# A change to a kernel

A Trainium2 kernel in raw Bass. Each change is traced through the code before it is run; then its result is given, and at the end why.

## The inputs

From the reference program:

~~~python
D_MODEL = 1024
BATCH = 1
SEQ = 512
DEPTH = 1
MIX_WIDTH = D_MODEL
POOL_WIDTH = D_MODEL // 4
POOL_WINDOWS = (2, 4, 8, 16)
POOL_GROUP = POOL_WIDTH // len(POOL_WINDOWS)
HEAD_DIM = 64
ATTN_WIDTH = MIX_WIDTH - POOL_WIDTH
N_HEADS = ATTN_WIDTH // HEAD_DIM
DILATED_CONFIGS = ((128, 1), (512, 4), (2048, 16))
BLOCK = 128
ROPE_THETA = 10000.0
IN_WIDTH = POOL_WIDTH + 3 * ATTN_WIDTH
_FF_RAW = -(-8 * D_MODEL // 3)
D_FF = ((_FF_RAW + 255) // 256) * 256
EPS = 1e-6
CHUNK = 64
Q_BLOCK = 128
H_DIFF = 4
H_FOX = 6
H_CHUNK = 6
N_PREV_CHUNKS = 8
REL_CLIP = 128
D_FF_2 = 2816
CONV_WIDTH = 3
PLE_DIM = 256
NEG_INF = -1e30
W_DIFF = H_DIFF * HEAD_DIM
W_FOX = H_FOX * HEAD_DIM
W_CHUNK = H_CHUNK * HEAD_DIM
MIX_WIDTH_2 = W_DIFF + W_FOX + W_CHUNK
IN_SIZES = (W_DIFF,) * 5 + (W_FOX,) * 3 + (H_FOX,) + (W_CHUNK,) * 3
IN_COLS = sum(IN_SIZES)
IN_SPLITS = tuple(int(c) for c in np.cumsum(IN_SIZES)[:-1])
_drawn_inputs = setup_inputs
def setup_inputs(seed=0):
    out = dict(first_inputs(seed))
    for name, value in second_inputs(seed + 1).items():
        if name != "x":
            out[name + "_2"] = value
    return out
def setup_inputs(seed=0):
    import zlib
    import numpy as np
    out = dict(_drawn_inputs(seed))
    spreads = {}
    factors = {'qk_gain_2': 3.888,
     'lam_params_2': 8.0,
     'subln_gain_2': 5.3,
     'rel_bias_2': 8.0,
     'conv_b_2': 6.306,
     'ln_ple_2': 38.568,
     'ln_ffn_2': 3.699}
    for name, (base, spread) in spreads.items():
        noise = np.random.default_rng([zlib.crc32(name.encode()), seed]).standard_normal(out[name].shape)
        drawn = base * np.exp(spread * noise) if base else spread * noise
        out[name] = __import__('jax').numpy.asarray(drawn.astype(out[name].dtype))
    for name, factor in factors.items():
        out[name] = (out[name] * factor).astype(out[name].dtype)
    return out
~~~

## The kernel

This version passes the check below. Parts that the changes do not touch are left out, as marked.

~~~python
from contextlib import ExitStack
import numpy as np
import concourse.bass as bass
from concourse import mybir
P = 128
S = 512
T = S // P
D = 1024
KB = D // P
FF = 2816
MT = FF // P
HD = 64
EPS = 1e-6
CW = 256
RB = 2
CHUNK = KB * CW
# ... lines 17 to 27 left out
FOX_GATE = FOX + 3 * 384
CHK = FOX_GATE + 6
DIFF_SCALE = 1.0 - 0.2
LAM_INIT = 0.2
NORMED = ("diff_qk", "fox_qk", "chk_qk")
TURNED = ("q", "k") + NORMED
def interleave(main, filler):
    out, done = [], 0
    for n, step in enumerate(main):
        out.append(step)
        want = len(filler) * (n + 1) // len(main)
        out += filler[done:want]
        done = want
    return out + filler[done:]
def attention_steps(units, after):
    out = []
    for n in range(max([len(units) + 3] + [m + 4 for m in after])):
        if 0 <= n - 2 < len(units):
            out.append(("T", units[n - 2]))
        if n < len(units):
            out.append(("S", units[n]))
        if 0 <= n - 3 < len(units):
# ... lines 50 to 96 stand in the diff
    chunks, steps = [], []
# ... lines 98 to 108 stand in the diff
        after[8 * h + 7].append(("combine", h))
        after[8 * h + 8].append(("combine_scale", h))
# ... lines 111 to 127 stand in the diff
        self.of, self.n = {}, dict(base)
        for s in steps:
            self.of[s] = dict(self.n)
            kind = s[0]
            if kind in ("proj", "poolproj", "poolmix"):
                self.n["product"] += 1
                self.n["bank"] += 1
            elif kind in ("qkT", "mixT", "decay"):
                self.n["turn"] += 1
            elif kind == "S":
                self.n["unit"] += 1
            elif kind == "out":
                self.n["product"] += 1
def two_blocks_kernel(nc, A, out):
    chunks1, steps1 = block1_plan()
    chunks2, steps2 = block2_plan()
    n1 = Counts(steps1, dict(product=0, bank=0, turn=0, unit=0))
    N_OUT, N_DOWN, N_UP = D // (RB * P), MT // RB, 2 * (MT // 2)
    C_OUT1 = len(chunks1)
    C_UP1 = C_OUT1 + N_OUT
    C_DOWN1 = C_UP1 + N_UP
    C_MIX2 = C_DOWN1 + N_DOWN
    C_OUT2 = C_MIX2 + len(chunks2)
    C_UP2 = C_OUT2 + N_OUT
    C_DOWN2 = C_UP2 + N_UP
    C_PP = C_DOWN2 + N_DOWN
    C_GATE = C_PP + 1
    C_END = C_GATE + D // CW
    G_OUT1 = n1.n["product"] - T
    G_UP1 = G_OUT1 + T * N_OUT
    G_DOWN1 = G_UP1 + 2 * N_UP
    G_MIX2 = G_DOWN1 + T * N_DOWN
    n2 = Counts(steps2, {**n1.n, "product": G_MIX2})
    G_OUT2 = n2.n["product"] - T
    G_UP2 = G_OUT2 + T * N_OUT
    G_DOWN2 = G_UP2 + 2 * N_UP
    G_PP = G_DOWN2 + T * N_DOWN
# ... lines 165 to 168 left out
    for b, (cnt, steps, chunks, c0, norm) in enumerate(((n1, steps1, chunks1, 0, 0), (n2, steps2, chunks2, C_MIX2, 2))):
        m = Mixer()
        m.b, m.cnt, m.steps, m.chunks, m.c0, m.norm = b, cnt, steps, chunks, c0, norm
        m.c_out, m.st0 = ((C_OUT1, 0), (C_OUT2, N_OUT + N_DOWN))[b]
        m.unit = {s[1]: cnt.of[s]["unit"] for s in steps if s[0] == "S"}
        m.consumed, m.rows, m.last_turn = {}, {}, {}
        for s in steps:
            if s[0] in ("proj", "poolproj"):
                m.consumed[s[1]] = cnt.of[s]["product"] + 1
                if chunks[s[1]][0] in TURNED:
                    m.rows[s[1], s[2]] = len(m.rows)
            if s[0] == "qkT":
                m.last_turn[s[1], s[2]] = cnt.of[s]["turn"] + 1
        m.turn_of_rows = [m.last_turn[k] for k in m.rows]
        mixers.append(m)
    with ExitStack() as ctx:
# ... lines 185 to 200 left out
        scratch = sb("scratch", [P, 2, CW])
        squares = sb("squares", [P, CW])
# ... lines 203 to 219 left out
        decay = sb("decay", [P, 2, T, 6])
# ... lines 221 to 225 left out
        ps = ctx.enter_context(nc.psum_tensor("ps", [P, 8, 512], F32))
# ... lines 227 to 241 left out
        sig = at("sig", 16, [P, 2, CW])
# ... lines 243 to 245 left out
        mixT = at("mixT", 0, [P, KB, S])
        qk1 = at("qk1", 16, [P, 2, 4, S])
        v1 = at("v1", 32, [P, 2, T, CW])
# ... lines 249 to 284 left out
        products_done = sem("products_done")
# ... lines 286 to 298 left out
        bank_read = sem("bank_read")
# ... lines 300 to 303 left out
        slot_read = sem("slot_read")
# ... lines 305 to 310 left out
        o_done = sem("o_done")
# ... lines 312 to 317 left out
        decay_ln = sem("decay_ln")
# ... lines 319 to 379 left out
        def over_chunks(eng, n, chunk, start=0):
            pairs = max(0, (n - 1 - start) // 2)
            if pairs > 1:
                with eng.Fori(0, pairs) as i:
                    for s in range(2):
                        chunk(2 * i + (start + s), start + s, False)
            else:
                pairs = 0
            for j in range(start + 2 * pairs, n):
                chunk(j, j, j == n - 1)
        block = ctx.enter_context(nc.Block())
        @block.sync
        def _(sp):
            def load(c, slot, src, rows=False, first=False):
# ... lines 394 to 396 left out
                sp.dma_start(dst, src).then_inc(raw_in[slot], 16)
            def cols(w, col):
                return w.rearrange("(k p) n -> p k n", p=P)[:, :, bass.ds(col, CW)]
            def rows(w):
# ... lines 401 to 413 left out
            def const(dst, src, **kw):
                sp.dma_start(dst, src, **kw).then_inc(const_in, 16)
# ... lines 416 to 447 left out
            load(C_PP, C_PP % 2, rows(A["w_ple_proj_2"][0])[0], rows=True)
            for j in range(D // CW):
                load(C_GATE + j, (C_GATE + j) % 2, cols(A["w_ple_gate_2"][0], CW * j))
            o = out[0].rearrange("(t p) n -> t p n", p=P)
            for j in range(D // CW):
                for t in range(T):
                    sp.wait_ge(final_done, T * j + t + 1)
                    sp.dma_start(o[t, :, CW * j:CW * j + CW], x[:, t, CW * j:CW * j + CW]).then_inc(out_in_dram, 16)
            sp.wait_ge(out_in_dram, 16 * T * (D // CW))
        @block.gpsimd
        def _(pool):
# ... lines 459 to 488 left out
            def mixer(mx):
                m_end = False
                for s in mx.steps:
                    kind = s[0]
                    if kind == "sum":
                        r = mx.rows[s[1], s[2]]
                        pool.wait_ge(ss_done, r + 1)
                        rstd(qk_rs[:, r % 2, :], qk_ss[:, r % 2, :], 4, HD).then_inc(rs_done, 1)
                    if kind == "proj" and mx.b == 1 and mx.chunks[s[1]][0] == "chk_v2" and s[2] == 0:
                        pool.wait_ge(biased, mx.unit[7, T - 1] + 1)
                        pool.dma_start(table[:, :, :], A["rel_table"]).then_inc(bias_in, 16)
                    if kind == "proj" and mx.b == 1 and mx.chunks[s[1]][0] == "chk_v" and s[2] == 0:
# ... lines 501 to 505 left out
                    if kind == "poolproj":
                        window_means(s[2], mx.cnt.of[s]["bank"] + 1)
            def window_means(m, copied):
                u, d, a, b = pool_u[:, m, :], pool_d[:, m, :], pool_a, pool_b
                pool.wait_ge(bank_read, copied)
                def widen(dst, src, sh):
                    link(pool.tensor_copy(dst[:, 0:sh], src[:, 0:sh]))
                    link(pool.tensor_tensor(dst[:, sh:S], src[:, sh:S], src[:, 0:S - sh], ALU.add))
# ... lines 514 to 518 left out
                for half, src in ((0, a), (1, b)):
                    lo = HD * half
                    win = 2 << (2 * m + half)
                    link(pool.tensor_scalar(d[lo:lo + HD], src[lo:lo + HD, :], 1.0 / win, None, ALU.mult))
                    link(pool.tensor_tensor(d[lo:lo + HD, 0:16], src[lo:lo + HD, 0:16],
                                            pool_inv[lo:lo + HD, m, :], ALU.mult))
# ... lines 525 to 554 left out
            pool.wait_ge(products_done, G_OUT2 + T)
# ... lines 556 to 564 left out
        def _(act):
            def split_hi(c, slot, quarter, free):
                if quarter == 0:
                    act.wait_ge(raw_in[slot], 8 * c + (16 - 8 * slot))
                    if free is not None:
                        act.wait_ge(products_done, free)
                q = slice(QUARTER * quarter, QUARTER * quarter + QUARTER)
                act.activation(w_hi[:, slot, q], w_raw[:, slot, q], ACT.Copy).then_inc(hi_done, 1)
            def norm(b, post, g_y, between=None):
# ... lines 574 to 579 left out
                for s in range(T + 2):
                    if s < T and post:
                        n = T * (b - 1) + s
                        act.wait_ge(products_done, g_y + s + 1)
# ... lines 584 to 601 left out
            def mixer(mx):
                for s in mx.steps:
                    kind, of = s[0], mx.cnt.of[s]
                    if kind in ("proj", "poolproj"):
                        c = mx.c0 + s[1] + 1
                        free = mx.consumed[s[1] - 1] if s[1] else (G_MIX2 if mx.b else None)
                        for q in ([s[2]] if kind == "proj" else [2 * s[2], 2 * s[2] + 1]):
                            split_hi(c, c % 2, q, free)
                    if kind == "proj" and mx.b == 1 and (s[1], s[2]) in mx.rows:
                        r = mx.rows[s[1], s[2]]
                        act.wait_ge(products_done, of["product"] + 1)
                        if r >= 2:
                            act.wait_ge(ss_done, r - 1)
                        act.activation(scratch[:, r % 2, :], ps[:, of["bank"] % 2, 0:CW], ACT.Square)\
# ... lines 616 to 618 left out
                        prob = (prob1, prob2)[mx.b][:, u % 3, 0:kn]
                        act.wait_ge(biased, u + 1)
                        act.activation(prob, prob, ACT.Exp, bias=neg_max[:, u % 8:u % 8 + 1], scale=-1.0,
                                       accum_out=den[:, u % 8:u % 8 + 1]).then_inc(exp_done, 1)
                    if kind == "T":
                        u, kn = mx.unit[s[1]], P * (s[1][1] + 1)
                        act.wait_ge(prob_turned, u + 1)
                        if u >= 2:
# ... lines 627 to 632 stand in the diff
                        else:
                            act.wait_ge(slot_read, mx.cnt.of["mixT", 1]["turn"] + 1)
                            act.wait_ge(pv_done, mx.unit[13, T - 1] + 1)
                        act.activation(out_hi[:, :, :], mixT[:, 0:RB, :], ACT.Copy).then_inc(st_hi_done, 1)
                    if kind == "decay_abs":
                        act.wait_ge(decay_in, 1)
                        act.activation(decay[:, 1, :, :], decay[:, 1, :, :], ACT.Exp).then_inc(decay_exp, 1)
# ... lines 640 to 648 stand in the diff
                    for t in range(T):
                        slot = (c0 + jslot + 1) % 2
# ... lines 651 to 657 stand in the diff
                def pair(i, first=False, last=False):
                    if last:
                        first_rows_hi()
                    for m in range(2):
                        for q in (2 * m, 2 * m + 1):
                            split_hi(2 * i + (c0 + 1), (c0 + 1) % 2, q, 4 * i + g0)
                        act.wait_ge(products_done, 4 * i + (g0 + m + 1))
                        if not first:
                            act.wait_ge(hid_done, 2 * i + (m - 1))
                        act.activation(act_gate[:, m, :], ps[:, m, :], ACT.Silu).then_inc(gate_silu, 1)
                    for q in range(4):
                        split_hi(2 * i + (c0 + 2), c0 % 2, q, 4 * i + (g0 + 2))
                pair(0, first=True)
                with act.Fori(1, N_UP // 2 - 1) as i:
                    pair(i)
                pair(N_UP // 2 - 1, last=True)
            def conv_swiglu(c0, g0, hid0):
                def tap(dst, m, src, col, sem_):
                    act.activation(dst[:, m, :], src, ACT.Identity, bias=conv_cols[:, 3, bass.ds(col, 1)],
                                   scale=conv_cols[:, 2, bass.ds(col, 1)]).then_inc(sem_, 1)
                def pair(i, first=False, last=False):
                    if last:
                        first_rows_hi()
                    for q in range(4):
                        split_hi(2 * i + (c0 + 1), (c0 + 1) % 2, q, 4 * i + g0)
                    if first:
# ... lines 684 to 686 left out
                    for m in range(2):
                        act.wait_ge(products_done, 4 * i + (g0 + m + 1))
                        if not first:
                            act.wait_ge(hid_done, 2 * i + (hid0 + m - 1))
                        tap(act_gate, m, ps[:, m, :], 2 * i + m, gate_tap)
                    for q in range(4):
                        split_hi(2 * i + (c0 + 2), c0 % 2, q, 4 * i + (g0 + 2))
# ... lines 694 to 696 left out
                    for m in range(2):
                        act.wait_ge(products_done, 4 * i + (g0 + m + 3))
                        tap(act_val, m, ps[:, 2 + m, :], 2 * i + (MT + m), val_tap)
                pair(0, first=True)
                with act.Fori(1, N_UP // 2 - 1) as i:
                    pair(i)
                pair(N_UP // 2 - 1, last=True)
            def first_weights(s):
                if s == 2:
                    for q in range(4):
                        split_hi(0, 0, q, None)
# ... lines 708 to 714 stand in the diff
            swiglu(C_UP1, G_UP1)
            row_products(hid, N_DOWN, C_DOWN1, G_DOWN1, N_OUT, [(hid_done, MT)])
# ... lines 717 to 723 stand in the diff
            act.wait_ge(products_done, G_PP - T)
            act.activation(st_hi[:, 1, :, :], pT[:, :, :], ACT.Copy).then_inc(st_hi_done, 1)
            def gate_weights(s):
                if 1 <= s <= T:
                    split_hi(C_GATE, C_GATE % 2, s - 1, G_PP)
            norm(4, False, G_PP - T, gate_weights)
            for t in range(T):
                act.wait_ge(products_done, G_PP + t + 1)
                act.activation(pp[:, t, :], ps[:, 2 * t:2 * t + 2, :].rearrange("p a n -> p (a n)"), ACT.Copy)\
                    .then_inc(pp_done, 1)
            for j in range(D // CW):
                for t in range(T):
                    n = T * j + t
                    if j + 1 < D // CW:
                        split_hi(C_GATE + j + 1, (C_GATE + j + 1) % 2, t, G_GATE + T * j)
                    act.wait_ge(products_done, G_GATE + n + 1)
                    if n >= 2:
                        act.wait_ge(final_done, n - 1)
                    act.activation(sig[:, n % 2, :], ps[:, n % 8, 0:CW], ACT.Sigmoid).then_inc(sig_done, 1)
        @block.vector
        def _(dve):
# ... lines 745 to 749 left out
            def split_lo(c, slot, quarter):
                dve.wait_ge(hi_done, 4 * c + (quarter + 1))
                q = slice(QUARTER * quarter, QUARTER * quarter + QUARTER)
                dve.tensor_tensor(w_lo[:, slot, q], w_raw[:, slot, q], w_hi[:, slot, q].bitcast(F32), ALU.subtract).then_inc(lo_done, 1)
            def norm(b, post, g_y, between=None):
                for s in range(T + 2):
# ... lines 756 to 766 left out
                    if s < T and b >= 3:
                        dve.wait_ge(products_done, g_y + s + 1)
# ... lines 769 to 789 left out
            EARLY = (("rows", 0, 0), ("rows", 0, 1))
# ... lines 791 to 795 left out
            def sum_squares(mx, s):
                r = mx.rows[s[1], s[2]]
# ... lines 798 to 801 left out
            def rows_of_projection(mx, s):
                kind, of = mx.chunks[s[1]][0], mx.cnt.of["proj", s[1], s[2]]
                t, bank = s[2], ps[:, of["bank"] % 2, :]
                dve.wait_ge(products_done, of["product"] + 1)
                if (s[1], s[2]) in mx.rows:
                    r = mx.rows[s[1], s[2]]
# ... lines 808 to 811 left out
                if kind in ("q", "k"):
                    w = heads4(work1[:, r % 2, 0:CW])
                    sw = heads4(scratch[:, r % 2, :])
                    src = heads4(bank[:, 0:CW])
                    half = HD // 2
                    dve.tensor_tensor(w, src, rope_cos[:, t:t + 1, :].to_broadcast([P, 4, HD]), ALU.mult)
                    dve.tensor_tensor(sw[:, :, 0:half], src[:, :, half:HD],
                                      rope_sin[:, t:t + 1, 0:half].to_broadcast([P, 4, half]), ALU.mult)
                    link(dve.tensor_tensor(sw[:, :, half:HD], src[:, :, 0:half],
                                           rope_sin[:, t:t + 1, half:HD].to_broadcast([P, 4, half]), ALU.mult))
                    dve.tensor_tensor(w, w, sw, ALU.add).then_inc(bank_read, 1)
                elif kind == "v":
                    dve.tensor_copy(v1[:, s[1] // 3 % 2, t, :], bank[:, 0:CW]).then_inc(bank_read, 1)
                elif kind == "chk_v":
                    dve.tensor_copy(va[:, t, 0:P], bank[:, 0:P]).then_inc(bank_read, 1)
                elif kind == "diff_v":
                    dve.tensor_copy(va[:, t, 0:CW], bank[:, 0:CW]).then_inc(bank_read, 1)
                elif kind == "fox_v":
                    dve.tensor_copy(vx[:, t, 0:CW], bank[:, 0:CW]).then_inc(bank_read, 1)
                elif kind == "chk_v2":
                    dve.tensor_copy(va[:, t, P:384], bank[:, 0:CW]).then_inc(bank_read, 1)
                elif kind == "fox_vg":
                    dve.tensor_tensor(decay[:, 0, t, :], bank[:, P:P + 6], gate_bias[:, :], ALU.add)
                    dve.tensor_copy(vx[:, t, CW:384], bank[:, 0:P]).then_inc(bank_read, 1)
                else:
                    if kind == "fox_qk":
                        w = work2[:, r % 2, :].rearrange("p (h d) -> p h d", d=HD + 2)
                        for j in range(2):
                            which, h = mx.chunks[s[1]][2][2 * j]
# ... lines 841 to 843 left out
                    else:
                        w = heads4(work2[:, r % 2, 0:CW])
                    dve.wait_ge(rs_done, r + 1)
                    dve.tensor_tensor(w, heads4(bank[:, 0:CW]),
                                      qk_rs[:, r % 2, :].rearrange("p (h o) -> p h o", o=1).to_broadcast([P, 4, HD]),
                                      ALU.mult).then_inc(bank_read, 1)
            def read_turned(mx, s, of):
                turn = ps[:, 7, :].rearrange("p (j n) -> p j n", n=P)
                dve.wait_ge(turned, of["turn"] + 1)
                if s[0] == "mixT":
                    if mx.b == 1 and s[1] < 2:
                        dve.tensor_scalar(mixT[:, s[1], :], ps[:, 7, :], gcol[:, 6:7], None, ALU.mult)\
                            .then_inc(slot_read, 1)
                    else:
                        dve.tensor_copy(mixT[:, s[1], :], ps[:, 7, :]).then_inc(slot_read, 1)
                    return
                chunk, tok = mx.chunks[s[1]], slice(P * s[2], P * s[2] + P)
                if chunk[0] in ("q", "k"):
                    first = 0 if chunk[0] == "q" else 2
                    dve.tensor_scalar(qk1[:, s[1] // 3 % 2, first:first + 2, tok], turn[:, 0:2, :],
                                      0.125 if first == 0 else 1.0, None, ALU.mult).then_inc(slot_read, 1)
                elif chunk[0] == "diff_qk":
                    g = 0 if chunk[2] < 4 else 1
                    dve.tensor_scalar(qa[:, chunk[2]:chunk[2] + 2, tok], turn[:, 0:2, :],
                                      gcol[:, g:g + 1], None, ALU.mult).then_inc(slot_read, 1)
                elif chunk[0] == "chk_qk":
                    for j in range(2):
                        which, h = chunk[2][2 * j]
                        tile, g = (h // 2, 4) if which == "q" else (3 + h // 2, 5)
                        ins = dve.tensor_scalar(qa[:, tile, tok], turn[:, j, :], gcol[:, g:g + 1], None, ALU.mult)
                    ins.then_inc(slot_read, 1)
                else:
                    for j in range(2):
                        which, h = chunk[2][2 * j]
                        tile, g = (h, 0) if which == "q" else (6 + h, 1)
                        ins = dve.tensor_scalar(fx[:, tile:tile + 2, tok], turn[0:HD + 2, 2 * j:2 * j + 2, :],
                                                fcol[:, g:g + 1], None, ALU.mult)
                    ins.then_inc(slot_read, 1)
            z_gate, e_gate = decay[:, 0, :, :], decay[:, 1, :, :]
            def decay_abs(mx):
                gates = max(mx.cnt.of[s]["bank"] for s in mx.steps if s[0] == "proj" and mx.chunks[s[1]][0] == "fox_vg")
                dve.wait_ge(bank_read, gates + 1)
                dve.scalar_tensor_tensor(out=e_gate, in0=z_gate, scalar=-1.0, in1=z_gate, op0=ALU.mult, op1=ALU.min)\
                    .then_inc(decay_in, 1)
            def decay_rows(of):
                dve.wait_ge(decay_ln, 1)
                dve.scalar_tensor_tensor(out=z_gate, in0=z_gate, scalar=0.0, in1=e_gate, op0=ALU.min, op1=ALU.subtract)\
                    .then_inc(decay_log, 1)
                dve.wait_ge(turned, of["turn"] + 1)
                f = ps[:, 7, 0:6 * T].rearrange("p (t h) -> p t h", t=T)
                dve.tensor_copy(augq[:, :, :, 0], f)
                dve.tensor_scalar(augk[:, :, :, 1], f, -1.0, None, ALU.mult).then_inc(slot_read, 1)
                dve.wait_ge(slot_read, of["turn"] + 1)
# ... lines 897 to 912 left out
            def mixer(mx):
                prob, otok = (prob1, prob2)[mx.b], (otok1, otok2)[mx.b]
                for s in mx.steps:
                    kind, of = s[0], mx.cnt.of[s]
                    if kind in ("proj", "poolproj"):
                        c = mx.c0 + s[1] + 1
                        for q in ([s[2]] if kind == "proj" else [2 * s[2], 2 * s[2] + 1]):
                            split_lo(c, c % 2, q)
                    if kind == "rows" and s not in EARLY:
                        rows_of_projection(mx, s)
                    elif kind == "sum":
                        sum_squares(mx, s)
                    elif kind == "poolproj":
                        dve.wait_ge(products_done, of["product"] + 1)
                        dve.tensor_copy(pool_u[:, s[2], :], ps[:, of["bank"] % 2, :]).then_inc(bank_read, 1)
                    elif kind == "poolmix":
                        dve.wait_ge(products_done, of["product"] + 1)
                        dve.tensor_scalar(mixT[:, s[1], :], ps[:, of["bank"] % 2, :], pool_gain[:, s[1]:s[1] + 1],
# ... lines 931 to 936 stand in the diff
                            .then_inc(st_lo_done, 1)
                    elif kind == "decay_abs":
                        decay_abs(mx)
                    elif kind == "decay_ln":
                        dve.wait_ge(decay_exp, 1)
                        dve.tensor_scalar(e_gate, e_gate, 1.0, None, ALU.add).then_inc(decay_sum, 1)
                    elif kind == "decay":
                        decay_rows(of)
                    elif kind == "combine":
                        combine(mx, s[1])
                    elif kind == "combine_scale":
                        combine_scale(s[1])
                    elif kind == "S":
# ... lines 950 to 962 left out
                    elif kind == "T":
# ... lines 964 to 966 left out
                    elif kind == "PV":
                        (m, t), u = s[1], mx.unit[s[1]]
                        dve.wait_ge(dve_chain, recips[u])
                        dve.wait_ge(pv_done, u + 1)
                        o = ps[:, 6, 0:HD]
                        dve.tensor_scalar(otok[:, m // 2 % 2, t, HD * (m % 2):HD * (m % 2) + HD], o,
                                          rden[:, u % 8:u % 8 + 1], None, ALU.mult).then_inc(o_done, 1)
            recips = []
            def link_later(ins):
# ... lines 976 to 982 stand in the diff
                                      st_hi[:, slot, :, :].bitcast(F32), ALU.subtract).then_inc(st_lo_done, 1)
                def chunk(j, jslot, last):
                    for t in range(T):
# ... lines 986 to 992 stand in the diff
                    .then_inc(st_lo_done, 1)
            def swiglu(c0, g0, st0):
                def pair(i, last=False):
                    if last:
                        first_rows_lo(st0)
                    for q in range(4):
                        split_lo(2 * i + (c0 + 1), (c0 + 1) % 2, q)
                    for q in range(4):
                        split_lo(2 * i + (c0 + 2), c0 % 2, q)
                    for m in range(2):
                        dve.wait_ge(gate_silu, 2 * i + (m + 1))
                        dve.wait_ge(products_done, 4 * i + (g0 + m + 3))
# ... lines 1005 to 1008 left out
                pair(N_UP // 2 - 1, last=True)
            def conv_swiglu(c0, g0, st0):
                def taps(dst, m, src, col, ready, count, chain0, done):
                    dve.wait_ge(ready, count)
                    dve.scalar_tensor_tensor(out=dst[:, m, 1:S], in0=src[:, 0:S - 1],
# ... lines 1014 to 1016 left out
                    return dve.scalar_tensor_tensor(out=dst[:, m, 2:S], in0=src[:, 0:S - 2],
                                                    scalar=conv_cols[:, 0, bass.ds(col, 1)], in1=dst[:, m, 2:S],
                                                    op0=ALU.mult, op1=ALU.add).then_inc(done, 1)
                def pair(i, first=False, last=False):
                    if last:
                        first_rows_lo(st0)
                    for q in range(4):
                        split_lo(2 * i + (c0 + 1), (c0 + 1) % 2, q)
                    if first:
# ... lines 1026 to 1031 left out
                    for q in range(4):
                        split_lo(2 * i + (c0 + 2), c0 % 2, q)
# ... lines 1034 to 1040 left out
                pair(0, first=True)
                with dve.Fori(1, N_UP // 2 - 1) as i:
                    pair(i)
                pair(N_UP // 2 - 1, last=True)
            def during_first_norm(s):
                if s == 2:
                    for q in range(4):
                        split_lo(0, 0, q)
                early_rows(mixers[0], s)
            norm(0, False, 0, during_first_norm)
# ... lines 1051 to 1057 stand in the diff
            dve.tensor_scalar(gcol[:, 6:7], gcol[:, 6:7], DIFF_SCALE, None, ALU.mult)
            dve.wait_ge(heads_in, 16 * N_HEADS)
            dve.tensor_scalar(fcol[0:HD, 0:1], fcol[0:HD, 0:1], 0.125, None, ALU.mult)
            dve.wait_ge(lam_exp, 1)
            link(dve.scalar_tensor_tensor(out=lam[:, 2:3], in0=lam[:, 3:4], scalar=-LAM_INIT, in1=lam[:, 2:3],
                                          op0=ALU.add, op1=ALU.subtract))
            norm(1, True, G_UP1 - T)
            swiglu(C_UP1, G_UP1, N_OUT)
            dve.wait_ge(hid_done, MT)
            row_products(hid, N_DOWN, C_DOWN1, G_DOWN1, N_OUT)
            norm(2, True, G_MIX2 - T, lambda s: early_rows(mixers[1], s))
# ... lines 1069 to 1075 stand in the diff
            row_products(hid, N_DOWN, C_DOWN2, G_DOWN2, 2 * N_OUT + N_DOWN)
            n_st = 2 * (N_OUT + N_DOWN)
            dve.wait_ge(st_hi_done, n_st + 1)
            dve.tensor_tensor(st_lo[:, 1, :, :], pT[:, :, :], st_hi[:, 1, :, :].bitcast(F32), ALU.subtract)\
                .then_inc(st_lo_done, 1)
            def gate_weights(s):
                if 1 <= s <= T:
                    split_lo(C_GATE, C_GATE % 2, s - 1)
            norm(4, False, G_PP - T, gate_weights)
            for j in range(D // CW):
                for t in range(T):
                    n = T * j + t
                    if j + 1 < D // CW:
                        split_lo(C_GATE + j + 1, (C_GATE + j + 1) % 2, t)
                    dve.wait_ge(pp_done, t + 1)
                    dve.wait_ge(sig_done, n + 1)
                    link(dve.tensor_tensor(sig[:, n % 2, :], sig[:, n % 2, :], pp[:, t, CW * j:CW * j + CW], ALU.mult))
                    xs = x[:, t, CW * j:CW * j + CW]
                    dve.tensor_tensor(xs, xs, sig[:, n % 2, :], ALU.add).then_inc(final_done, 1)
        @block.tensor
        def _(pe):
# ... lines 1097 to 1102 left out
            def turn(b, t):
# ... lines 1104 to 1108 left out
            def turn_ahead(b, t):
                for t2 in ((0, 1), (2,), (3,), ())[t]:
                    turn(b, t2)
            def projection(bank, t, slot):
                _, hi, lo = by_cols(slot)
                tok = slice(P * t, P * t + P)
                return products(ps[:, bank, 0:CW],
                                [(h_hi[:, k, tok], h_lo[:, k, tok], hi[:, k, :], lo[:, k, :])
                                 for k in range(KB)])
            def turned_projection(bank, m, slot):
                _, hi, lo = by_cols(slot)
                col = slice(P * m, P * m + P)
                return products(ps[:, bank, :], [(hi[:, k, col], lo[:, k, col], h_hi[:, k, :], h_lo[:, k, :])
                                                 for k in range(KB)])
            def mixer(mx):
                prob, probT, work = (prob1, prob2)[mx.b], (probT1, probT2)[mx.b], (work1, work2)[mx.b]
                for s in mx.steps:
                    kind, of = s[0], mx.cnt.of[s]
                    if kind in ("proj", "poolproj", "poolmix"):
                        if kind == "proj" and s[1] == 0:
                            turn_ahead(mx.norm, s[2])
                        if kind != "poolmix":
                            c = mx.c0 + s[1]
                            if s[2] == 0:
                                pe.wait_ge(lo_done, 4 * (c + 1))
                            pe.wait_ge(h_lo_done, T * mx.norm + (s[2] + 1 if kind == "proj" else T))
                        if of["bank"] >= 2:
                            pe.wait_ge(bank_read, of["bank"] - 1)
                    if kind == "proj":
                        projection(of["bank"] % 2, s[2], c % 2).then_inc(products_done, 1)
                    elif kind == "poolproj":
                        turned_projection(of["bank"] % 2, s[2], c % 2).then_inc(products_done, 1)
                    elif kind == "poolmix":
                        pe.wait_ge(pool_out, s[1] + 1)
                        pe.wait_ge(heads_in, 16 * N_HEADS)
                        pe.matmul(ps[:, of["bank"] % 2, :], pool_w[:, s[1], :], pool_d[:, s[1], :],
                                  start=True, stop=True).then_inc(products_done, 1)
                    elif kind == "out":
                        n = mx.cnt.n
                        for sem_, v in (((bank_read, n["bank"]),), ((biased, n["unit"]),), ((probT_done, n["unit"]),),
                                        ((o_done, n["unit"]), (slot_read, n["turn"])))[s[1]]:
                            pe.wait_ge(sem_, v)
                        pe.wait_ge(lo_done, 4 * (mx.c_out + 1))
                        pe.wait_ge(st_lo_done, mx.st0 + 1)
                        row_tile(s[1], out_hi, out_lo, mx.c_out % 2, True, False).then_inc(products_done, 1)
                    elif kind in ("qkT", "mixT", "decay"):
                        if of["turn"] >= 1:
                            pe.wait_ge(slot_read, of["turn"])
                        if kind == "qkT":
                            r = mx.rows[s[1], s[2]]
                            if r == 0:
                                pe.wait_ge(h_lo_done, T * (mx.norm + 1))
                            pe.wait_ge(bank_read, mx.cnt.of["proj", s[1], s[2]]["bank"] + 1)
                            if mx.chunks[s[1]][0] == "fox_qk":
# ... lines 1163 to 1171 left out
                        elif kind == "mixT":
                            src, last = row_source(mx.b, s[1])
                            if last is None:
                                pe.wait_ge(combined, 2 * s[1] + 2)
                            else:
                                pe.wait_ge(o_done, mx.unit[last] + 1)
                            for t in range(T):
                                tr = pe.transpose(ps[:, 7, P * t:P * t + P], src[:, t, :], ident[:, :])
                            tr.then_inc(turned, 1)
                        else:
                            pe.wait_ge(constants_set, 2)
                            pe.wait_ge(decay_log, 1)
                            for t in range(T):
                                for j in range(t + 1):
                                    mm = pe.matmul(ps[:, 7, 6 * t:6 * t + 6], (tri if j == t else ones)[:, :],
                                                   decay[:, 0, j, :], start=(j == 0), stop=(j == t))
                            mm.then_inc(turned, 1)
                    elif kind == "S":
                        (m, t), u = s[1], mx.unit[s[1]]
                        q, k, _, _ = map_operands(mx.b, m)
                        if t == 0:
                            pe.wait_ge(slot_read, rows_turned(mx, m))
# ... lines 1194 to 1197 left out
                    elif kind == "T":
# ... lines 1199 to 1206 left out
                    elif kind == "PV":
                        (m, t), u = s[1], mx.unit[s[1]]
                        v = map_operands(mx.b, m)[2]
                        if t == 0:
                            pe.wait_ge(bank_read, values_read(mx, m))
# ... lines 1212 to 1218 left out
            def row_tile(t, rows_hi, rows_lo, slot, first, last):
                _, hi, lo = by_rows(slot)
                tok = slice(P * t, P * t + P)
                for k in range(RB):
                    for half in range(2):
                        col = slice(512 * half, 512 * half + 512)
                        bank = ps[:, 2 * t + half, :]
                        pe.matmul(bank, rows_hi[:, k, tok], hi[:, k, col], start=first and k == 0, stop=False,
                                  skip_group_check=True)
                        pe.matmul(bank, rows_hi[:, k, tok], lo[:, k, col], start=False, stop=False,
                                  skip_group_check=True)
                        mm = pe.matmul(bank, rows_lo[:, k, tok], hi[:, k, col], start=False,
                                       stop=last and k == RB - 1, skip_group_check=True)
                return mm
            def row_products(n, c0, st0, start=0, order=range(T), bank_waits={}):
                def chunk(j, jslot, last, first=False):
                    pe.wait_ge(lo_done, 4 * j + 4 * (c0 + 1))
                    pe.wait_ge(st_lo_done, j + (st0 + 1))
                    js = jslot % 2
                    for t in (order if first else range(T)):
                        if first:
                            for s, v in bank_waits.get(t, ()):
                                pe.wait_ge(s, v)
                        row_tile(t, st_hi[:, js], st_lo[:, js], (c0 + jslot) % 2, first, last)\
                            .then_inc(products_done, 1)
                if start == 0:
                    chunk(0, 0, n == 1, first=True)
                over_chunks(pe, n, chunk, start=1)
            def up_products(c0, b, gate_read, gate0, hid0, small_turns=None):
                def gates_of_half(m, half):
                    _, hi, lo = by_cols(c0 % 2)
                    tok, col = slice(256 * half, 256 * half + 256), slice(P * m, P * m + P)
                    return products(ps[:, m, tok], [(hi[:, k, col], lo[:, k, col], h_hi[:, k, tok], h_lo[:, k, tok])
                                                    for k in range(KB)])
                def pair(i, first):
                    for which in range(2):
                        pe.wait_ge(lo_done, 8 * i + 4 * (c0 + which + 1))
                        for m in range(2):
# ... lines 1257 to 1261 left out
                            if not (first and which == 0):
                                turned_projection(2 * which + m, m, (c0 + which) % 2).then_inc(products_done, 1)
                        if first and which == 0:
# ... lines 1265 to 1273 left out
                            for m in range(2):
                                gates_of_half(m, 1).then_inc(products_done, 1)
# ... lines 1276 to 1302 left out
            pe.wait_ge(st_lo_done, 2 * (N_OUT + N_DOWN) + 1)
            for t in range(T):
                turn_ahead(4, t)
                pe.wait_ge(h_lo_done, 4 * T + t + 1)
                row_tile(t, st_hi[:, 1], st_lo[:, 1], C_PP % 2, True, True).then_inc(products_done, 1)
            for j in range(D // CW):
                for t in range(T):
# ... lines 1310 to 1316 left out
                    projection(n % 8, t, (C_GATE + j) % 2).then_inc(products_done, 1)
# ... lines 1318 to 1360 left out
~~~

## The check

Each version is built for the chip and then run in the instruction-level simulator with its race detector on. The run must end, and the outputs must be finite and agree with the reference within bounds. A version can fail by a data race, a semaphore race, a deadlock, NaN or inf, wrong values, a read of memory that it has not written, or a refusal by the build. The simulator fills memory that was never written with NaN and refuses most reads of bytes that still belong to an earlier tile.

## Change 1, to the kernel above

~~~diff
--- before.py
+++ after.py
@@ -50,47 +50,55 @@
             out.append(("PV", units[n - 3]))
         out += after.get(n - 3, [])
     return out
-def last_attention_steps(units, after, filler):
+def last_attention_steps(units, after, fillers):
     main = attention_steps(units, after)
     end = main.index(("S", units[-1])) + 2
-    early = end - 3 * 6
-    out = interleave(main[:early], filler) + main[early:end]
+    out, cuts = [], [end * n // len(fillers) for n in range(len(fillers) + 1)]
+    for lo, hi, filler in zip(cuts, cuts[1:], fillers):
+        out += interleave(main[lo:hi], filler)
     t1, pv1 = main.index(("T", units[-1])), main.index(("PV", units[-1]))
     out += main[end:t1] + [("out", 0)] + main[t1:pv1] + [("out", 1)] + main[pv1:pv1 + 1] + [("out", 2)]
     return out + main[pv1 + 1:] + [("out", 3)]
-def projection_steps(chunks, first, extra=None):
-    projs = [(c, t) for c in range(first, len(chunks)) for t in range(T)]
-    out = []
+def projection_steps(chunks, ends, extra=None):
+    projs = [(c, t) for c in range(len(chunks)) for t in range(T)]
+    runs = [[]]
     for n in range(len(projs) + 2):
+        new = []
         if n < len(projs):
-            out.append(("proj",) + projs[n])
-        if 1 <= n <= len(projs):
-            out.append(("rows",) + projs[n - 1])
-        if n >= 2 and chunks[projs[n - 2][0]][0] in TURNED:
-            out.append(("qkT",) + projs[n - 2])
-        if n < len(projs) and chunks[projs[n][0]][0] in NORMED:
-            out.append(("sum",) + projs[n])
-        out += (extra or {}).get(n, [])
-    return out
+            new.append(("proj",) + projs[n])
+        kind = [chunks[projs[n - j][0]][0] if 0 <= n - j < len(projs) else None for j in range(3)]
+        if kind[1] in NORMED:
+            new.append(("rows",) + projs[n - 1])
+        if kind[0] and kind[0] not in NORMED:
+            new.append(("rows",) + projs[n])
+        if kind[2] in NORMED:
+            new.append(("qkT",) + projs[n - 2])
+        if kind[1] in TURNED and kind[1] not in NORMED:
+            new.append(("qkT",) + projs[n - 1])
+        if kind[0] in NORMED:
+            new.append(("sum",) + projs[n])
+        new += (extra or {}).get(n, [])
+        for step in new:
+            runs[-1].append(step)
+            last = ends[len(runs) - 1] - 1 if len(runs) <= len(ends) else None
+            if step == ("qkT" if last is not None and chunks[last][0] in TURNED else "rows", last, T - 1):
+                runs.append([])
+    return runs
 def block1_plan():
     chunks, steps = [], []
-    def project(g):
-        first = len(chunks)
-        chunks.extend([("q", 256 + CW * g), ("k", 1024 + CW * g), ("v", 1792 + CW * g)])
-        return projection_steps(chunks, first)
-    steps += project(0)
+    for g in range(3):
+        chunks += [("v", 1792 + CW * g), ("q", 256 + CW * g), ("k", 1024 + CW * g)]
+    runs = projection_steps(chunks, (3, 6, 9))
+    chunks.append(("pool", 0))
+    steps += runs[0]
     for g in range(3):
         units = [(4 * g + h, t) for h in range(4) for t in range(T)]
         after = {8 * j + 8: [("mixT", 2 + 2 * g + j)] for j in range(2)}
         if g < 2:
-            filler = project(g + 1)
+            steps += interleave(attention_steps(units, after), runs[g + 1])
         else:
-            c = len(chunks)
-            chunks.append(("pool", 0))
-            filler = [("poolproj", c, 0), ("poolproj", c, 1), ("poolmix", 0), ("poolmix", 1), ("out_rows",)]
-        if g < 2:
-            steps += interleave(attention_steps(units, after), filler)
-        else:
+            c = len(chunks) - 1
+            filler = [[("poolproj", c, 0), ("poolproj", c, 1)], [], [("poolmix", 0), ("poolmix", 1), ("out_rows",)], []]
             steps += last_attention_steps(units, after, filler)
     return chunks, steps
 def block2_plan():
@@ -98,11 +106,14 @@
     six = [("q", h) for h in range(6)] + [("k", h) for h in range(6)]
     chunks += [("diff_v", DIFF_V, None)]
     chunks += [("diff_qk", col, tile) for col, tile in ((DIFF_Q1, 0), (DIFF_K1, 4), (DIFF_Q2, 2), (DIFF_K2, 6))]
-    steps += projection_steps(chunks, 0)
-    first = len(chunks)
     chunks += [("fox_vg", FOX + 1024, None), ("fox_v", FOX + 768, None)]
     chunks += [("fox_qk", FOX + CW * j, six[4 * j:4 * j + 4]) for j in range(3)]
-    fox = projection_steps(chunks, first, {4: [("decay_abs",)], 5: [("decay_ln",)], 6: [("decay",)]})
+    chunks += [("chk_qk", CHK + CW * j, six[4 * j:4 * j + 4]) for j in range(3)]
+    chunks += [("chk_v2", CHK + 896, None), ("chk_v", CHK + 768, None)]
+    gates = 6 * T - 1
+    runs = projection_steps(chunks, (5, 10, 15),
+                            {gates + 1: [("decay_abs",)], gates + 2: [("decay_ln",)], gates + 3: [("decay",)]})
+    steps += runs[0]
     units = [(m, t) for m in range(8) for t in range(T)]
     after = {n: [] for n in range(40)}
     for h in range(4):
@@ -111,17 +122,13 @@
         if h % 2:
             after[8 * h + 9].append(("mixT", h // 2))
     after = {n: a for n, a in after.items() if a}
-    steps += interleave(attention_steps(units, after), fox)
-    first = len(chunks)
-    chunks += [("chk_v2", CHK + 896, None), ("chk_v", CHK + 768, None)]
-    chunks += [("chk_qk", CHK + CW * j, six[4 * j:4 * j + 4]) for j in range(3)]
-    chk = projection_steps(chunks, first)
+    steps += interleave(attention_steps(units, after), runs[1])
     units = [(8 + m, t) for m in range(6) for t in range(T)]
     after = {8 * j + 8: [("mixT", 2 + j)] for j in range(3)}
-    steps += interleave(attention_steps(units, after), chk)
+    steps += interleave(attention_steps(units, after), runs[2])
     units = [(14 + m, t) for m in range(6) for t in range(T)]
     after = {8 * j + 8: [("mixT", 5 + j)] for j in range(3)}
-    steps += last_attention_steps(units, after, [("out_rows",)])
+    steps += last_attention_steps(units, after, [[("out_rows",)], []])
     return chunks, steps
 class Counts:
     def __init__(self, steps, base):
@@ -627,6 +634,9 @@
                             act.wait_ge(pv_done, u - 1)
                         act.activation((probT1, probT2)[mx.b][:, u % 2, 0:kn], ps[:, 4 + u % 2, 0:kn], ACT.Copy)\
                             .then_inc(probT_done, 1)
+                    if kind == "out":
+                        c = mx.c_out + 1
+                        split_hi(c, c % 2, s[1], mx.consumed[len(mx.chunks) - 1])
                     if kind == "out_rows":
                         if mx.b == 0:
                             act.wait_ge(bank_read, of["bank"])
@@ -640,9 +650,7 @@
                     if kind == "decay_ln":
                         act.wait_ge(decay_sum, 1)
                         act.activation(decay[:, 1, :, :], decay[:, 1, :, :], ACT.Ln).then_inc(decay_ln, 1)
-            def row_products(src, n, c0, g0, st0, ready=()):
-                for s, v in ready:
-                    act.wait_ge(s, v)
+            def row_products(src, n, c0, g0, st0, ready, start=0):
                 def rows_hi(j, slot):
                     act.activation(st_hi[:, slot, :, :], src[:, bass.ds(2 * j, RB), :], ACT.Copy).then_inc(st_hi_done, 1)
                 def chunk(j, jslot, last):
@@ -651,7 +659,13 @@
                         split_hi(c0 + j + 1, slot, t, g0 + T * j)
                         if t == 0 and not last:
                             rows_hi(j + 1, (jslot + 1) % 2)
-                over_chunks(act, n, chunk)
+                if start == 0:
+                    for t in range(T):
+                        split_hi(c0 + 1, (c0 + 1) % 2, t, g0)
+                for s, v in ready:
+                    act.wait_ge(s, v)
+                rows_hi(1, 1)
+                over_chunks(act, n, chunk, start=1)
             def first_rows_hi():
                 act.activation(st_hi[:, 0, :, :], hid[:, 0:RB, :], ACT.Copy).then_inc(st_hi_done, 1)
             def swiglu(c0, g0):
@@ -708,7 +722,7 @@
             norm(0, False, 0, first_weights)
             mixer(mixers[0])
             row_products(mixT, N_OUT, C_OUT1, G_OUT1, 0,
-                         [(slot_read, n1.n["turn"]), (bank_read, n1.n["bank"]), (products_done, G_OUT1 + 2)])
+                         [(slot_read, n1.n["turn"]), (bank_read, n1.n["bank"]), (products_done, G_OUT1 + 2)], start=1)
             act.wait_ge(lam_sum, 1)
             act.activation(lam[:, 2:4], lam[:, 0:2], ACT.Exp).then_inc(lam_exp, 1)
             norm(1, True, G_UP1 - T)
@@ -717,7 +731,7 @@
             norm(2, True, G_MIX2 - T)
             mixer(mixers[1])
             row_products(mixT, N_OUT, C_OUT2, G_OUT2, N_OUT + N_DOWN,
-                         [(slot_read, n2.n["turn"]), (bank_read, n2.n["bank"]), (products_done, G_OUT2 + 2)])
+                         [(slot_read, n2.n["turn"]), (bank_read, n2.n["bank"]), (products_done, G_OUT2 + 2)], start=1)
             norm(3, False, G_UP2 - T)
             conv_swiglu(C_UP2, G_UP2, MT)
             row_products(hid, N_DOWN, C_DOWN2, G_DOWN2, 2 * N_OUT + N_DOWN, [(hid_done, 2 * MT)])
@@ -931,6 +945,8 @@
                                           None, ALU.mult).then_inc(bank_read, 1)
                     elif kind in ("qkT", "mixT"):
                         read_turned(mx, s, of)
+                    elif kind == "out":
+                        split_lo(mx.c_out + 1, (mx.c_out + 1) % 2, s[1])
                     elif kind == "out_rows":
                         dve.wait_ge(st_hi_done, mx.st0 + 1)
                         dve.tensor_tensor(out_lo[:, :, :], mixT[:, 0:RB, :], out_hi[:, :, :].bitcast(F32), ALU.subtract)\
@@ -976,7 +992,7 @@
                 chain[0] += 1
                 ins.then_inc(dve_chain, 1)
                 recips.append(chain[0])
-            def row_products(src, n, c0, g0, st0):
+            def row_products(src, n, c0, g0, st0, start=0):
                 def rows_lo(j, slot):
                     dve.wait_ge(st_hi_done, j + (st0 + 1))
                     dve.tensor_tensor(st_lo[:, slot, :, :], src[:, bass.ds(2 * j, RB), :],
@@ -986,7 +1002,11 @@
                         split_lo(c0 + j + 1, (c0 + jslot + 1) % 2, t)
                         if t == 0 and not last:
                             rows_lo(j + 1, (jslot + 1) % 2)
-                over_chunks(dve, n, chunk)
+                if start == 0:
+                    for t in range(T):
+                        split_lo(c0 + 1, (c0 + 1) % 2, t)
+                rows_lo(1, 1)
+                over_chunks(dve, n, chunk, start=1)
             def first_rows_lo(st0):
                 dve.wait_ge(st_hi_done, st0 + 1)
                 dve.tensor_tensor(st_lo[:, 0, :, :], hid[:, 0:RB, :], st_hi[:, 0, :, :].bitcast(F32), ALU.subtract)\
@@ -1051,7 +1071,7 @@
             mixer(mixers[0])
             dve.wait_ge(bank_read, n1.n["bank"])
             dve.wait_ge(slot_read, n1.n["turn"])
-            row_products(mixT, N_OUT, C_OUT1, G_OUT1, 0)
+            row_products(mixT, N_OUT, C_OUT1, G_OUT1, 0, start=1)
             link(dve.tensor_tensor(lam_prod[:, :, :], lam_in[:, :, 0, :], lam_in[:, :, 1, :], ALU.mult))
             dve.tensor_reduce(lam[:, 0:2], lam_prod[:, :, :], AX, ALU.add).then_inc(lam_sum, 1)
             dve.tensor_scalar(gcol[:, 0:6:2], gcol[:, 0:6:2], 0.125, None, ALU.mult)
@@ -1069,7 +1089,7 @@
             mixer(mixers[1])
             dve.wait_ge(bank_read, n2.n["bank"])
             dve.wait_ge(slot_read, n2.n["turn"])
-            row_products(mixT, N_OUT, C_OUT2, G_OUT2, N_OUT + N_DOWN)
+            row_products(mixT, N_OUT, C_OUT2, G_OUT2, N_OUT + N_DOWN, start=1)
             norm(3, False, G_UP2 - T)
             conv_swiglu(C_UP2, G_UP2, 2 * N_OUT + N_DOWN)
             dve.wait_ge(hid_done, 2 * MT)
~~~

### Trace

1. Hunks in order.
 - `last_attention_steps` takes several fillers and cuts `main[:end]` into equal parts.
 - `projection_steps` now builds one continuous stream split into runs. `rows` of un-normed chunks moves to its own projection's index, and `qkT` of q/k one index later.
 - `block1_plan` orders the chunks v, q, k and appends pool at index 9.
 - `block2_plan` uses one 15-chunk stream, with chk_qk before chk_v2 and chk_v.
 - ACT and DVE `out` steps split weight chunk `c_out + 1` (w_hi, w_lo, hi_done, lo_done).
 - `row_products` on ACT and DVE peels chunk 0 and loops from 1. Call sites pass `start=1` for the out products.

2. Block 1 runs. Index n=12 gives proj(3,0), rows(3,0), qkT(2,3), so run 0 ends there. Run 1 is n=13..24: 6 steps for v, 16 proj/rows for q and k, 8 qkT, then proj(6,0) and rows(6,0), 32 in all. Run 2 ends at n=36 with qkT(8,3). At n=36 `kind[0]` is None and is guarded. `None in NORMED` is False. After the third cut `last` is None, so no more cuts occur.

3. Does rows(6,0) overwrite v1 too early? It writes `v1[:, s[1] // 3 % 2, t, :]` = slot 0, token 0, while group 0 attention still reads slot 0. Main has 16·3 + 2 = 50 steps. rows(6,0) is filler index 30, next to last. It is emitted when 32·(n+1)//50 reaches 31: at n+1=48 the value is 30, at 49 it is 31. It therefore follows main[48]. The last main steps are PV(unit 15), then mixT, so main[48] is that PV. On DVE that step holds `dve.wait_ge(pv_done, u + 1)` = 16, ahead of the write. One main step earlier would have raced; this placement is ordered.

4. The other early entries: rows(3,0) goes to v1 slot 1, idle in run 0. Chunk 4 and 5 turns write qk1 slot 1 during group 0, which uses slot 0. Group 2 turns write slot 0 in run 2, after every group 0 S was consumed through `biased` on DVE. The index `s[1] // 3` still gives the group for v at 3g.

5. Could DVE block on rows(n) straight after proj(n)? rows(n) waits products_done for n. PE's proj(n) needs `bank_read >= bank - 1`, that is rows(n-2), and at a chunk start lo_done 4(c+1), done during the previous chunk. Both precede it on DVE. PE's qkT(n-2), or older, stands before proj(n) and needs only earlier reads. No cycle appears.

6. Does bank_read still rise in bank order? At the normed to un-normed border, n=20 in block 2 gives proj(5,0), rows(4,3), rows(5,0), qkT(4,2). At n=21: proj(5,1), rows(5,1), qkT(4,3), and run 0 ends. Order holds. At the opposite border the un-normed rows are already out and the normed ones lag one index. The same holds for poolproj and poolmix, which follow all rows.

7. Work buffers: q/k rows use `work1[:, r % 2]`; row r-2 is turned at index n-1, before proj(n) in PE order. The wait in lines 808 to 811 is left out, though `turn_of_rows` is rebuilt from the new steps. A wait on row r-2's turn would be reachable.

8. Block 2 gates: chunk 5 is fox_vg, its last projection index 5·4+3 = 23 = `gates`. decay_abs at 24 waits for bank_read of that bank, raised by rows(5,3) at 23. decay_ln is at 25 and decay at 26. The first fox_qk rows come at 29, after decay. Turn numbers follow the list, and PE waits decay_log, which DVE raises before waiting `turned`. That closes.

9. The run 1 end: n=40 has proj(10,0), rows(9,3), qkT(9,2), sum(10,0); n=41 has proj(10,1), rows(10,0), qkT(9,3), and sum(10,1) falls into run 2. Does the gap matter? ACT's square sits in scratch until sum(10,1), and rows(10,1) comes after that sum. Diff `combine` steps fall between; their lines are left out, but fox projections and sums are split by combine steps in the same stream.

10. qa and va reuse: qkT(10,0) first writes qa in run 2, after the whole diff attention has passed through DVE. chk_v2 and chk_v write va after the last diff PV wait. Fox reads fx and vx. chk attention begins only after run 2 is out.

11. Pool: the table load at proj(13,0) waits `biased` for unit (7,3), long past. Building at chk_v is left out; it is earlier in order than the chk units. The sums of chk_qk now precede it, so rs_done does not depend on it.

12. EARLY in block 1 is now v, writing v1 at arena offset 32 during norm 0 instead of work1. PE's projections of tokens 0 and 1 supply the data. Whether norm 0 keeps something live at that offset stands in lines left out.

13. `values_read` and `rows_turned` are left out. If they search kinds, the reorder is harmless; a fixed index for k would matter. The printed lines do not decide this.

14. Fillers: block 1 has poolproj in the first quarter, poolmix and out_rows in the third. Empty lists give `want` 0. The out_rows wait on bank_read `of["bank"]` covers both poolmix reads. In block 2 out_rows ends the first half; its ACT waits are mixT 1's slot_read and pv_done for unit (13,3), both from earlier attention.

15. New `out` splits: chunk c_out+1 shares a slot with the last mixer chunk c_out-1. ACT waits `mx.consumed[len(mx.chunks) - 1]`, the last product that read w_hi and w_lo there. For block 1 that is poolproj(9,1). Chunk c_out was split by that last chunk's own step, so hi_done counts stay sequential. DVE waits hi_done 4c+quarter+1, which orders its w_lo write too. The raw load's gate is left out, but its slot was read out by split_lo of c_out-1. Each of PE's out waits needs nothing behind the split of its own step.

16. `row_products`: with n=4, start=1, pairs = 1, so j=1,2,3 unroll. With n=11, pairs = 4 covers j=1..8, then 9 and 10. jslot 1 and 2 keep the parity of j. Chunk 1 splits c0+2 after g0+T. PE's loop already starts at 1. rows_hi(1,1) comes after `ready`, including G_OUT+2; for down, after the g0 wait and hid_done. Its next slot reuse waits g0+T·j, so chunk j-1's readers are finished. rows_lo(1,1) waits st_hi_done st0+2.

17. Weighing: each printed place closes. The riskiest new access is rows(6,0) into v1 slot 0, closed by `dve.wait_ge(pv_done, u + 1)` of the final PV one entry before. Residual doubt rests on the arena under v1 in the first norm and on the hidden wait helpers; a fault there could show as a data race. The forecast is a pass.

Verdict before the run: it passes the check (chance of passing: 77 in 100).

### Result

The version passed the check.

## Why change 1 passed

A near version failed with a data race:

~~~text
RaceCondition: Single-core race (core 0)
READ(va_83) without proper synchronization with prior op WRITE(va_83) which is DVE instruction #918, but this READ is only synchronized with DVE instructions through #917.
Prior Instruction I-4166 : DVE TensorCopy wait:S[products_done]>=185 out=[dt.float32@va_83_set+128:[[1536, 128], [1, 256]]] in=[dt.float32@ps_set:[[4096, 128], [1, 256]]]  update:S[bank_read]++1
[cut]
~~~

From that version to this one:

~~~diff
--- before.py
+++ after.py
@@ -109,6 +109,6 @@
     chunks += [("fox_vg", FOX + 1024, None), ("fox_v", FOX + 768, None)]
     chunks += [("fox_qk", FOX + CW * j, six[4 * j:4 * j + 4]) for j in range(3)]
+    chunks += [("chk_qk", CHK + CW * j, six[4 * j:4 * j + 4]) for j in range(3)]
     chunks += [("chk_v2", CHK + 896, None), ("chk_v", CHK + 768, None)]
-    chunks += [("chk_qk", CHK + CW * j, six[4 * j:4 * j + 4]) for j in range(3)]
     gates = 6 * T - 1
     runs = projection_steps(chunks, (5, 10, 15),
~~~

The change cuts one projection stream into runs, and each run's tail carries steps of the next chunk. At the cut after chunk 9, run 1 is interleaved with diff attention, whose values lie in `va`. Here chunk 10 is `chk_qk`. Index 40 gives proj(10,0), and index 41 gives proj(10,1) and rows(10,0) before qkT(9,3) ends the run. rows(10,0) writes `work2`, so no `va` write enters run 1. `chk_v2` is chunk 13, in run 2, after the last diff `dve.wait_ge(pv_done, u + 1)`.

In the near version chunk 10 was `chk_v2`. Its rows are emitted at their own index, so rows(10,0) and rows(10,1) fell inside run 1. The message's write, `va_83_set+128`, 256 columns, is `va[:, t, P:384]` at t = 0. By count rows(10,0) is filler index 62, the 63rd of 67 steps, emitted after main[99], the PV of unit 29, with units 30 and 31 still to read `va`. The message does not name the reader; one of those PV products is likely. PE waits for `values_read` only of the current group's chunks, and before the PV of unit 30 its `o_done` wait reaches only DVE's step of unit 29, so nothing makes that product wait for this write.

The deciding rule comes from the code and the message: rows that overwrite a shared buffer must stand behind its last reader.

On a chip. No chip run of this version is shown, and a pass in the simulator leaves that open.

The trace in hindsight. The forecast was right. Steps 9 and 10 decide it: run 1 ends with only `chk_qk` work from the next group, and `chk_v2` and `chk_v` write `va` after the last diff PV wait. Step 3 does the same count for `v1`, and 32, 50 and main[48] all recount. Step 17 names `v1` rather than `va` as the riskiest access. Steps 7, 9, 12, 13 and 15 rested partly on left-out lines: the `work1` wait, `combine`, the arena during the first norm, `values_read` with `rows_turned`, and the gate of the raw load. The pass settles these doubts for the simulator's check only.

To carry over. When a projection stream is cut into runs that overlap attention, list the next group's steps that spill before each cut, and check that none overwrites a buffer the current attention still reads.
